# A change to a kernel

A Trainium2 kernel in raw Bass. Each change is traced through the code before it is run; then its result is given, and at the end why.

## The inputs

From the reference program:

~~~python
D_MODEL = 1024
BATCH = 1
SEQ = 512
DEPTH = 2
N_MIXERS = 2
CHUNK = 64
RMS_EPS = 1e-6
RWKV_HEAD = 64
RWKV_HEADS = D_MODEL // RWKV_HEAD
DECAY_LORA = max(32, int(round(1.8 * D_MODEL ** 0.5 / 32)) * 32)
A_LORA = max(32, int(round(1.8 * D_MODEL ** 0.5 / 32)) * 32)
GATE_LORA = max(32, int(round(0.6 * D_MODEL ** 0.8 / 32)) * 32)
GN_EPS = 64e-5
N_SHIFT_MIX = 6
SGU_BLOCK = 128
D_SGU = D_MODEL
SGU_GROUPS = 8
SGU_GROUP_DIM = D_SGU // SGU_GROUPS
LN_EPS = 1e-5
D_FF = -(-8 * D_MODEL // (3 * 256)) * 256
N_A = (DEPTH + 1) // N_MIXERS + (0 if N_MIXERS == 2 else 0)
N_B = DEPTH // N_MIXERS
DEPTH_2 = 1
D_MIX = D_MODEL
MLA_HEADS = 4
MLA_NOPE = 128
MLA_ROPE = 64
MLA_QK = MLA_NOPE + MLA_ROPE
MLA_V = 128
MLA_Q_LORA = 384
MLA_KV_LORA = 256
DIFF_HEADS = 4
DIFF_DQK = 64
DIFF_DV = 2 * DIFF_DQK
IN_MLA = MLA_Q_LORA + MLA_KV_LORA + MLA_ROPE
IN_DIFF_Q = DIFF_HEADS * 2 * DIFF_DQK
IN_DIFF_V = DIFF_HEADS * DIFF_DV
IN_COLS = IN_MLA + 2 * IN_DIFF_Q + IN_DIFF_V
def setup_inputs(seed=0):
    out = dict(first_inputs(seed))
    for name, value in second_inputs(seed + 1).items():
        if name != "x":
            out[name + "_2"] = value
    return out
def setup_inputs(seed=0):
    import zlib
    import numpy as np
    out = dict(_drawn_inputs(seed))
    spreads = {}
    factors = {'rwkv_w1': 2.992,
     'rwkv_w2': 2.965,
     'rwkv_gn_b': 2.947,
     'sgu_b_in': 4.106,
     'sgu_ln_b': 7.747,
     'ada_b_2': 8.0,
     'norm1_g_2': 8.0,
     'mla_q_lat_g_2': 8.0,
     'mla_w_q_up_2': 8.0,
     'mla_kv_lat_g_2': 8.0,
     'mla_w_kv_up_2': 5.291,
     'mla_q_g_2': 8.0,
     'mla_k_g_2': 8.0,
     'diff_q_g_2': 8.0,
     'diff_k_g_2': 8.0,
     'diff_lq1_2': 64.0,
     'diff_lk1_2': 64.0,
     'diff_lq2_2': 8.0,
     'diff_lk2_2': 8.0,
     'diff_subln_g_2': 8.0,
     'norm2_g_2': 8.0,
     'peer_w_q_2': 5.805,
     'peer_sub_keys_2': 5.794,
     'peer_u_2': 6.44,
     'peer_v_2': 5.791}
    for name, (base, spread) in spreads.items():
        noise = np.random.default_rng([zlib.crc32(name.encode()), seed]).standard_normal(out[name].shape)
        drawn = base * np.exp(spread * noise) if base else spread * noise
        out[name] = __import__('jax').numpy.asarray(drawn.astype(out[name].dtype))
    for name, factor in factors.items():
        out[name] = (out[name] * factor).astype(out[name].dtype)
    return out
~~~

## The kernel

This version passes the check below. Parts that the changes do not touch are left out, as marked.

~~~python
from contextlib import ExitStack
import numpy as np
import concourse.bass as bass
from concourse import mybir
F32 = mybir.dt.float32
R32 = mybir.dt.float32r
U8 = mybir.dt.uint8
U32 = mybir.dt.uint32
BF16 = mybir.dt.bfloat16
ALU = mybir.AluOpType
ACT = mybir.ActivationFunctionType
AX = mybir.AxisListType
T = 512
D = 1024
NT = T // 128
KD = D // 128
BASE = 16512
KB = 1024
AT_X, AT_RAW, AT_SPLIT, AT_PHASE, AT_CONST = 0, 16, 32, 56, 194
# ... lines 20 to 29 left out
        self.queue, self.at = queue, at
# ... lines 31 to 42 left out
class Queue:
# ... lines 44 to 52 left out
        before = self.done
        self.done = tok = Tok(self, len(self.items))
        self.items.append((fn, args, kw, waits, None))
        self.before = before
        return tok
    def dma(self, fn, out, in_, dsem, w=None):
        self(fn, out, in_, w=w)
        self.items[-1] = self.items[-1][:4] + (dsem.sem,)
        self.done = self.before
        dsem.value += 16
        return Landed(dsem.sem, dsem.value)
    def last(self):
        return self.done
# ... lines 66 to 70 left out
    def flush(self, eng):
        seen = {}
        for i, (fn, args, kw, waits, dsem) in enumerate(self.items):
            need = {}
            for t in waits:
                sem, value = (t.queue.sem, t.queue.rank[t.at]) if isinstance(t, Tok) else (t.sem, t.value)
# ... lines 77 to 87 left out
class Place:
    def __init__(self, ap, dsem=None):
        self.ap, self.dsem, self.busy, self.last = ap, dsem, False, []
    @property
    def free(self):
        return self.last
    @free.setter
    def free(self, toks):
        self.last, self.busy = toks, False
class Turns:
    def __init__(self, places):
        self.places, self.n = places, 0
    def get(self):
        p = self.places[self.n % len(self.places)]
        self.n += 1
        assert not p.busy
        p.busy = True
        return p
def program(nc, I, out, ctx, first="rwkv", last="peer"):
    def sem(name):
        return ctx.enter_context(nc.semaphore(name))
    M, SP = Queue(sem("s_pe")), Queue(sem("s_sp"))
    S, V, G = (Queue(sem(n), chained=True) for n in ("s_act", "s_dve", "s_pool"))
    pe, act, dve, pool, sp = nc.tensor, nc.scalar, nc.vector, nc.gpsimd, nc.sync
    def place(name, kb, shape, dt=F32):
        return nc.alloc_sbuf_tensor_at(name, shape, dt, offset=BASE + kb * KB)
    X = place("x_rows", AT_X, [128, 4, D])[:, :, :]
    raws = Turns([Place(place(f"raw{i}", AT_RAW + 4 * i, [128, 1024])[:, :], DmaSem(sem(f"s_w{i}")))
# ... lines 116 to 119 left out
    def f(kb, cols):
        if (kb, cols) not in views:
            views[kb, cols] = place(f"f{kb}_{cols}", AT_PHASE + kb, [128, cols])
        return views[kb, cols][:, :]
    def fF(kb, k=8):
        return f(kb, k * 512).rearrange("p (k t) -> p k t", k=k)
    def fT(kb):
        return f(kb, 4 * D).rearrange("p (t d) -> p t d", t=4)
    def pair(name, kb, k):
        return [place(f"{name}_{n}", AT_PHASE + kb + 2 * k * h, [128, k, 512], R32)[:, :, :]
                for h, n in enumerate("hl")]
    psum = Turns([Place(ctx.enter_context(nc.psum_tensor(f"bank{i}", [128, 512], F32))[:, :]) for i in range(8)])
# ... lines 132 to 137 left out
    ident = sb("ident", [128, 128])
# ... lines 139 to 142 left out
    gb0 = sb("gb0", [128, D])
    gb1 = sb("gb1", [128, D])
    small = sb("small", [128, 416])
# ... lines 146 to 150 left out
    s_m = DmaSem(sem("s_m"))
# ... lines 152 to 167 left out
    for v, vec in enumerate((VEC1, VEC2)):
        at = 0
# ... lines 170 to 178 left out
        b.free = [vec_ready]
    vec_ready = V(dve.tensor_copy, masks[:, :, :].rearrange("p a b -> p (a b)"), extra[:, 256:1536], w=c_all)
    extra_free = vec_ready
    def vec(name, k):
        v, at = stacks[name]
        return (vec1, vec2)[v][:, at + k:at + k + 1]
    def bcol(dst, vector, dsem, w):
        return SP.dma(sp.dma_start, dst, vector.partition_broadcast(128), dsem, w=w)
    turn = [0]
    def evac(out_, in_, w, scale=None):
        turn[0] += 1
        if turn[0] % 2:
            if scale is None:
                return S(act.copy, out_, in_, w=w)
            return S(act.activation, out_, in_, ACT.Copy, scale=scale, w=w)
        if scale is None:
            return V(dve.tensor_copy, out_, in_, w=w)
        return V(dve.tensor_scalar, out_, in_, scale, None, ALU.mult, w=w)
# ... lines 197 to 199 left out
    def plan(W, rows, n0, n1, split=True):
        groups = []
        for g0 in range(n0, n1, 512):
            gw = min(512, n1 - g0)
            per, k, group = 1024 // gw, 0, []
            while k < len(rows):
                kn = 1
                while kn < per and k + kn < len(rows) and rows[k][1] == 128 and rows[k + kn][1] == 128:
                    kn += 1
                group.append(len(chunks))
                chunks.append((W, rows, k, kn, g0, gw, split))
                k += kn
            groups.append((g0, gw, group))
        plans.append((rows, groups, split))
    def fetch():
        W, rows, k, kn, g0, gw, split = chunks[len(staged)]
        slot = raws.get()
        r0, rn = rows[k]
        dst = slot.ap[0:rn, 0:kn * gw].rearrange("p (k n) -> p k n", k=kn)
        src = W[r0:r0 + kn * rn, g0:g0 + gw].rearrange("(k p) n -> p k n", k=kn)
        here = SP.dma(sp.dma_start, dst, src, slot.dsem, w=slot.free)
        if not split:
            staged.append((dst, None, here, slot))
            return
        two = splits.get()
        hi, lo = [x[0:rn, 0:kn * gw].rearrange("p (k n) -> p k n", k=kn) for x in two.ap]
        th = S(act.copy, hi, dst, w=[here, two.free])
        tl = V(dve.tensor_tensor, lo, dst, hi.bitcast(F32), ALU.subtract, w=[th, here, two.free])
        slot.free = [th, tl]
        staged.append((hi, lo, [th, tl], two))
    def chunk(i):
# ... lines 231 to 237 stand in the diff
        nk = len(rows)
        n0 = groups[0][0]
        reads = {}
        for g0, gw, group in groups:
            cols = [(j, min(128, gw - j)) for j in range(0, gw, 128)] if kind == "F" else \
                [(j, 128) for j in range(0, 512, 128)]
            banks = [psum.get() for _ in cols]
            for c in group:
                hi, lo, here, slot = chunk(c)
                _, _, k0, kn, *_ = chunks[c]
                for k in range(k0, k0 + kn):
                    x = operand(k)
                    parts = [(hi, x[0]), (hi, x[1]), (lo, x[0])] if split else [(hi, x)]
                    toks = []
                    for (j, m), b in zip(cols, banks):
                        for n, (a, y) in enumerate(parts):
                            w = [here, deps(k), b.free if k == 0 else None]
                            fl = dict(start=k == 0 and n == 0, stop=k == nk - 1 and n == len(parts) - 1, w=w)
                            if kind == "F":
                                t = M(pe.matmul, b.ap[0:m, :], a[:, k - k0, j:j + m], y, **fl)
                            else:
                                t = M(pe.matmul, b.ap[:, 0:gw], y[:, j:j + 128], a[:, k - k0, :], **fl)
# ... lines 260 to 265 stand in the diff
                else:
                    b.free = flat(take(j // 128, g0, gw, b.ap[:, 0:gw], t))
            for _ in range(2):
                if later:
                    later.pop(0)()
        return reads
    def two_parts(src, parts, k, w, eng=None):
        th = S(act.copy, parts[0][:, k, :], src, w=w)
        return [th, V(dve.tensor_tensor, parts[1][:, k, :], src, parts[0][:, k, :].bitcast(F32), ALU.subtract,
                      w=[w, th])]
    def rows_of(n):
        return [(r, min(128, n - r)) for r in range(0, n, 128)]
    def rstd(cols, n, eps, w, view=None):
        c = small[:, cols] if view is None else view
        t = V(dve.tensor_scalar, c, c, 1.0 / n, eps, ALU.mult, ALU.add, w=w)
        t = S(act.sqrt, c, c, w=t)
        return V(dve.reciprocal, c, c, w=t)
    def rms_rows(src, n, junk, at, w):
        for tt in range(NT):
            t = S(act.activation, junk, src(tt), ACT.Square, accum_out=small[:, at + tt:at + tt + 1],
                  w=[w(tt) if callable(w) else w, ])
        return rstd(slice(at, at + NT), n, 1e-6, t)
    def to_fm(src, nft, dst, gain, w, take=None):
        out_ = []
        for ft in range(nft):
            b = psum.get()
            for tt in range(NT):
                t = M(pe.transpose, b.ap[:, tt * 128:(tt + 1) * 128], src(tt, ft), ident[:, :],
                      w=[b.free if tt == 0 else None, w(tt) if callable(w) else w])
            if take is not None:
                e = take(ft, b.ap, t)
            else:
                e = evac(dst(ft), b.ap, t, scale=gain(ft) if gain else None)
            b.free = flat(e)
            out_.append(e)
        return out_
    def split_take(dst, gain, shift=None, tmp=None, w=None):
        tw = [Place(x) for x in tmp] if tmp else None
        def take(ft, b, t):
            g = gain(ft) if gain else 1.0
            if shift is None:
                th = S(act.activation, dst[0][:, ft, :], b, ACT.Copy, scale=g, w=[t, w])
                return [th, V(dve.scalar_tensor_tensor, dst[1][:, ft, :], b, g, dst[0][:, ft, :].bitcast(F32),
                              ALU.mult, ALU.subtract, w=[t, th])]
            p = tw[ft % 2]
            e = V(dve.tensor_scalar, p.ap, b, g, shift(ft), ALU.mult, ALU.add, w=[t, p.free])
            p.free = two_parts(p.ap, dst, ft, [e, w])
            split_take.done[ft] = p.free
# ... lines 314 to 316 left out
    def norm_rows(x, tmp, w):
# ... lines 318 to 320 left out
    def norm_fm(x, tmp, dst, gain, w, shift=None, temps=None):
# ... lines 322 to 325 left out
    gb = {"free0": None, "free1": None}
# ... lines 327 to 330 left out
        for tt in range(NT):
# ... lines 332 to 341 left out
    def ffn(i, x_done):
# ... lines 343 to 346 left out
        hd = norm_fm(X, rows, h, lambda ft: vec(f"ng{i}2", ft), x_done)
        tmp = Turns([Place(f(120 + 2 * q, 512)) for q in range(8)])
        for p in tmp.places:
            p.free = [M.last()]
        ready, at = {}, {}
# ... lines 352 to 367 left out
        last = [ready[j] for j in range(nf)]
# ... lines 369 to 374 left out
    def rwkv_plan():
        W = I["rwkv_w_rkv"][0]
# ... lines 377 to 387 left out
    def rwkv(x_done):
        h, xx = fF(0), fF(16)
        xs = pair("mixed", 32, 8)
        r_, k_, ta, lw = fF(64), fF(80), fF(96), fF(112)
        v_ = fT(112)
# ... lines 393 to 395 left out
        hd = to_fm(lambda tt, ft: rows[:, tt, ft * 128:(ft + 1) * 128], KD, lambda ft: h[:, ft, :],
# ... lines 397 to 421 left out
        rt, kt, vt, wt, at, gt = {}, {}, {}, {}, {}, {}
# ... lines 423 to 429 left out
        def lora(i, width, mid):
# ... lines 431 to 436 left out
            md = {}
# ... lines 438 to 505 left out
        later.extend([lambda k=k: keys(k) for k in range(KD)])
# ... lines 507 to 514 left out
        md = lora(3, 64, ACT.Tanh)
        expand(64, md, fin_w)
        md = lora(4, 64, ACT.Copy)
# ... lines 518 to 520 left out
        md = lora(5, 160, ACT.Sigmoid)
# ... lines 522 to 560 left out
        free = [None, None]
# ... lines 562 to 565 left out
        for ch in range(4):
            cs = slice(ch * 128, (ch + 1) * 128)
            turn_bk(ch)
            for gp in range(2):
# ... lines 570 to 593 left out
                def turned(u, src, dst, w):
                    B, hv, hs = units[u]
                    b = psum.get()
                    for i in range(2):
                        t = M(pe.transpose, b.ap[:, i * 128:(i + 1) * 128], B[src][:, 2 * hv + i, :], ident[:, :],
                              w=[at_[u][src], b.free])
                    b.free = at_[u][dst] = S(act.copy, B[dst][:, hs, :], halves(b), w=[t, w])
# ... lines 601 to 663 left out
                if ch < 3:
                    b = psum.get()
                    for i, pf in enumerate(pairs):
# ... lines 667 to 672 left out
                        if ch:
                            t = M(pe.matmul, b.ap[:, o], ident[:, :], ST[:, pf, :], start=False, stop=True,
                                  skip_group_check=True)
                    bb = b.ap.rearrange("p (h x) -> p h x", h=4)
                    es = []
                    for q in range(2):
                        pr = slice(64 * q, 64 * q + 64)
# ... lines 680 to 693 left out
                def n1(steps=steps):
# ... lines 695 to 704 left out
                def n3(steps=steps, gc=gc, vo=vo, bo=bo, used=ufree):
# ... lines 706 to 708 left out
                    e2 = G(pool.tensor_tensor, v8, v8, bo, ALU.mult, w=[used, bonus_t])
# ... lines 710 to 739 left out
    def sgu(x_done):
# ... lines 741 to 743 left out
        hd = norm_fm(X, o, h, lambda ft: vec("ng10", ft), x_done)
# ... lines 745 to 756 left out
        for half in range(2):
# ... lines 758 to 772 left out
        bl = bcol(bb0, I["sgu_b_in"][0, D:2 * D], DmaSem(sem("s_bb")), start)
# ... lines 774 to 784 left out
        for tt in range(NT):
            e0 = V(dve.bn_stats, st[:, tt, 0:6], v[:, tt, 0:512], w=vd[tt, 0])
            e1 = V(dve.bn_stats, st[:, tt, 6:12], v[:, tt, 512:1024], w=vd[tt, 512])
# ... lines 788 to 792 left out
        for tt in range(NT):
# ... lines 794 to 799 left out
        for g in range(8):
            b = psum.get()
            for tt in range(NT):
                oc = b.ap[:, tt * 128:(tt + 1) * 128]
                M(pe.matmul, oc, one, bsr[:, g * 128:(g + 1) * 128], start=True, stop=False, w=[b.free, l0, o1],
                  skip_group_check=True)
# ... lines 806 to 810 left out
        od = [[] for _ in range(NT)]
        def take_o(tt, n0, n, b, t):
            e = evac(o[:, tt, n0:n0 + n], b, t)
            od[tt].append(e)
            return e
        gemm("T", lambda k: (us2[0][:, k, :], us2[1][:, k, :]), take_o, lambda k: us[k])
        return post_add(o, f(0, D), lambda tt: [od[tt], M.last()], I["norm_gains"][1, 1], x_done)
    mod = small[:, 256:304]
    def ada_plan():
        for g in range(12):
            plan(I["ada_w_2"][0], rows_of(D), g * 512, g * 512 + 512, split=False)
    def ada_units():
        sc = small[:, 240:248]
        _, at = stacks["c"]
        e0 = S(act.activation, sc, vec2[:, at:at + 8], ACT.Silu, w=vec_ready)
        _, ab = stacks["adab"]
        ends = []
        def piece(g):
            b = psum.get()
            _, groups, _ = plans[taken[0]]
            taken[0] += 1
            for c in groups[0][2]:
                w_, _, here, slot = chunk(c)
                _, _, k0, kn, *_ = chunks[c]
                for k in range(kn):
                    for j in range(4):
                        first_one = k0 + k + j == 0
                        t = M(pe.matmul, b.ap[:, j:j + 1], w_[:, k, j * 128:(j + 1) * 128],
                              sc[:, k0 + k:k0 + k + 1], start=first_one, stop=k0 + k == 7, w=[here, e0, b.free],
                              skip_group_check=True)
                slot.free = [t]
            e = V(dve.tensor_tensor, mod[:, 4 * g:4 * g + 4], b.ap[:, 0:4], vec2[:, ab + 4 * g:ab + 4 * g + 4],
                  ALU.add, w=t)
            b.free = [e]
            ends.append(e)
            if g == 11:
                for at_, col, name in ((304, 8, "n1"), (312, 32, "n2")):
                    a = stacks[name][1]
                    ends.append(V(dve.scalar_tensor_tensor, small[:, at_:at_ + 8], mod[:, col:col + 8], 1.0,
                                  vec2[:, a:a + 8], ALU.add, ALU.mult, w=ends))
        return [lambda g=g: piece(g) for g in range(12)], ends
    def gate_rows(dst, col, w):
        out_ = []
        for hf in range(2):
            b = psum.get()
            for i in range(4):
                k = hf * 4 + i
                t = M(pe.matmul, b.ap[:, i * 128:(i + 1) * 128], mod[:, col + k:col + k + 1].to_broadcast([128, 128]),
                      ident[:, :], start=True, stop=True, w=[w, b.free])
            e = V(dve.tensor_copy, dst[:, hf * 512:(hf + 1) * 512], b.ap, w=t)
            b.free = [e]
# ... lines 862 to 868 stand in the diff
    def attn(x_done, md):
        hF = pair("attnh", 0, 8)
        x2 = [x_done, md]
        hd = norm_fm(X, fT(32), hF, lambda ft: small[:, 304 + ft:305 + ft], x2, shift=lambda ft: mod[:, ft:ft + 1],
                     temps=[f(134, 512), f(136, 512)])
# ... lines 874 to 886 stand in the diff
        gq, gk, gm, gmk = (tl[:, 256 + 64 * i:320 + 64 * i] for i in range(4))
        lam = tl[:, 512:768]
        ls = tl[:, 768:776]
        SP.dma(sp.dma_start, cosr, I["k_cos"].rearrange("(t p) n -> p t n", p=128), s_m, w=start)
        SP.dma(sp.dma_start, sinr, I["k_sin"].rearrange("(t p) n -> p t n", p=128), s_m, w=start)
        for dst, src in ((gq, I["diff_q_g_2"][0]), (gk, I["diff_k_g_2"][0]), (gm, I["mla_q_g_2"][0, 128:192]),
                         (gmk, I["mla_k_g_2"][0, 128:192]), (lam[:, 0:64], I["diff_lq1_2"][0]),
# ... lines 894 to 912 stand in the diff
        ln = []
        for tt in range(NT):
# ... lines 915 to 920 stand in the diff
                   split_take(l3, lambda ft: vec("qlat", ft), w=pj_end))
        kd = to_fm(lambda tt, ft: pj[:, tt, 384 + ft * 128:384 + (ft + 1) * 128], 2, None, None,
                   lambda tt: ln[tt], split_take(l2, lambda ft: vec("kvlat", ft), w=pj_end))
        qt_ = f(71, 4 * 768).rearrange("p (t n) -> p t n", t=4)
        kv = fT(87)
        td = [[] for _ in range(NT)]
        def take_q(tt, n0, n, b, t):
            e = evac(qt_[:, tt, n0:n0 + n], b, [t, start])
            td[tt].append(e)
            return e
        def take_kv(tt, n0, n, b, t):
            e = evac(kv[:, tt, n0:n0 + n], b, [t, start])
            td[tt].append(e)
# ... lines 934 to 1098 stand in the diff
            e = V(dve.tensor_tensor, tmp[:, tt, n0:n0 + n], b, gb0[:, n0:n0 + n], ALU.mult, w=[t, g1, fence])
            xn[tt].append(V(dve.tensor_tensor, X[:, tt, n0:n0 + n], X[:, tt, n0:n0 + n], tmp[:, tt, n0:n0 + n],
                            ALU.add, w=[e, x_done]))
            return e
        gemm("T", lambda k: (mF[0][:, k, :], mF[1][:, k, :]), take_x, lambda k: mt[k])
        gb["free0"] = xn[-1]
        return [t for x in xn for t in x]
    def peer_plan():
        plan(I["peer_w_q_2"][0], rows_of(D), 0, 2048)
    def peer(x_done, md):
        hF = pair("peerh", 0, 8)
        hd = norm_fm(X, fT(32), hF, lambda ft: small[:, 312 + ft:313 + ft], [x_done, md],
                     shift=lambda ft: mod[:, 24 + ft:25 + ft], temps=[f(134, 512), f(136, 512)])
        start = [M.last(), hd, x_done]
        g2 = gate_rows(gb1[:, :], 40, [md, gb["free1"]])
        qF = fF(32, 16)
        kn_ = f(64, 2048).rearrange("p (s d) -> p s d", s=16)
        kT = f(72, 2048).rearrange("p (s n) -> p s n", s=16)
        kl = SP.dma(sp.dma_start, kn_, I["peer_sub_keys_2"][0].rearrange("h s n d -> n (h s) d"), s_m, w=start)
        kd = []
        for g in range(4):
            b = psum.get()
            for i in range(4):
                t = M(pe.transpose, b.ap[:, i * 128:(i + 1) * 128], kn_[:, g * 4 + i, :], ident[:, :],
                      w=[kl, b.free])
            e = evac(kT[:, g * 4:g * 4 + 4, :], b.ap.rearrange("p (a b) -> p a b", a=4), t)
# ... lines 1125 to 1127 left out
        def take_q(j, m, b, t):
            qd[j] = evac(qF[:, j, :], b, [t, start])
            return qd[j]
        gemm("F", lambda k: (hF[0][:, k, :], hF[1][:, k, :]), take_q, lambda k: hd[k])
# ... lines 1132 to 1142 left out
        fa, fb = take(128), take(128)
# ... lines 1144 to 1147 left out
        iot = gb0[:, 0:128]
        iob = gb0[:, 0:16]
        trs = [gb0[:, 144 + i * 128:272 + i * 128] for i in range(3)]
# ... lines 1151 to 1162 left out
        Eu = Turns([Place(place(f"eu{q}", AT_RAW + 4 * q, [128, 1024])[:, :], DmaSem(sem(f"s_eu{q}")))
# ... lines 1164 to 1166 left out
        Eg = Turns([Place(place(f"eg{q}", AT_RAW + 28 + 2 * q, [128, 512])[:, :], DmaSem(sem(f"s_eg{q}")))
# ... lines 1168 to 1172 left out
        def turn_rows(u, ul, tb):
            es = []
            for hf in range(2):
# ... lines 1176 to 1182 left out
                e2 = V(dve.tensor_tensor, tb.ap[1][:, hs], b.ap, tb.ap[0][:, hs].bitcast(F32), ALU.subtract,
# ... lines 1184 to 1199 left out
        def early_load(j):
            u = Eu.get()
            early[j] = [u, SP.dma(sp.dma_start, u.ap, Ud[:, j, :], u.dsem, w=u.free)]
        def early_turn(j):
            tb = Et.get()
            early[j] = [tb, turn_rows(*early[j], tb)]
        def early_unit(j):
# ... lines 1207 to 1212 left out
            g.free = [G.dma(pool.dma_start, Ad[j], g.ap, g.dsem, w=e)]
# ... lines 1214 to 1225 left out
        for tt in range(NT):
# ... lines 1227 to 1253 left out
            for h in range(8):
                ch = cand[:, h * 256:(h + 1) * 256]
                c3 = ch.rearrange("p (a b) -> p a b", a=16)
                b_ = V(dve.tensor_tensor, c3, s4[:, h, 0, :].unsqueeze(2).to_broadcast([128, 16, 16]),
# ... lines 1258 to 1260 left out
                b_ = V(dve.max, m0, ch, w=b_)
                b_ = V(dve.max_index, i0, m0, ch, w=b_)
                b_ = V(dve.match_replace, ch, m0, ch, -3.0e38, w=b_)
                b_ = V(dve.max, m1, ch, w=b_)
# ... lines 1265 to 1269 left out
            x1 = V(dve.tensor_single_scalar, au, fpu, 4, ALU.logical_shift_right, w=fr[-1])
            x2 = V(dve.tensor_single_scalar, bu, fpu, 15, ALU.bitwise_and, w=fr[-1])
            x1 = V(dve.tensor_copy, fa, au, w=x1)
# ... lines 1273 to 1275 left out
            for src, half, dst, xw in ((fa, 0, ii, x1), (fb, 1, jj, x2)):
                s3 = src.rearrange("p (h k) -> p h k", h=8)
                for h in range(8):
                    c3 = cand[:, h * 256:(h + 1) * 256].rearrange("p (k a) -> p k a", k=16)
                    e1 = V(dve.tensor_tensor, c3, s3[:, h, :].unsqueeze(2).to_broadcast([128, 16, 16]),
                           iob.unsqueeze(1).to_broadcast([128, 16, 16]), ALU.is_equal, w=[e, xw, it])
                    e1 = V(dve.tensor_tensor, c3, c3, f4[:, h, half, :].unsqueeze(1).to_broadcast([128, 16, 16]),
# ... lines 1283 to 1328 left out
        fence = [written, awritten, M.last(), V.last(), S.last(), G.last(), start]
        NG = 64
        def slots(kb, n, name, cols):
            return Turns([Place(f(kb + q * cols // 256, cols), DmaSem(sem(f"{name}{q}"))) for q in range(n)])
# ... lines 1333 to 1362 left out
        def loads(g):
# ... lines 1364 to 1369 left out
            for x in range(2):
                if 2 * g < NEARLY:
                    u = gl.get()
                    us.append((u, SP.dma(sp.dma_start, u.ap, Ad[2 * g + x], u.dsem, w=u.free)))
                else:
                    u = Ub.get()
                    us.append((u, SP.dma(sp.dma_start, u.ap, Ud[:, 2 * g + x, :], u.dsem, w=u.free)))
                v = Vb.get()
                vl = SP.dma(sp.dma_start, v.ap, Vd[:, 2 * g + x, :], v.dsem, w=v.free)
# ... lines 1379 to 1417 left out
        for tt in range(NT):
# ... lines 1419 to 1427 left out
    md = "attn" in run or "peer" in run
# ... lines 1429 to 1437 left out
        core_work, md = ada_units()
# ... lines 1439 to 1453 left out
    SP(sp.nop, w=od)
# ... lines 1455 to 1506 left out
~~~

## The check

Each version is built for the chip and then run in the instruction-level simulator with its race detector on. The run must end, and the outputs must be finite and agree with the reference within bounds. A version can fail by a data race, a semaphore race, a deadlock, NaN or inf, wrong values, a read of memory that it has not written, or a refusal by the build. The simulator fills memory that was never written with NaN and refuses most reads of bytes that still belong to an earlier tile.

## Change 1, to the kernel above

~~~diff
--- before.py
+++ after.py
@@ -231,7 +231,7 @@
         while len(staged) < min(i + 1 + AHEAD, len(chunks)):
             fetch()
         return staged[i]
-    later = []
+    later, beside = [], []
     def gemm(kind, operand, take, deps):
         rows, groups, split = plans[taken[0]]
         taken[0] += 1
@@ -260,6 +260,8 @@
                         toks.append(t)
                     reads[k] = t
                 slot.free = [t]
+                if beside:
+                    beside.pop(0)()
             for (j, m), b, t in zip(cols, banks, toks):
                 if kind == "F":
                     b.free = flat(take((g0 - n0 + j) // 128, m, b.ap[0:m, :], t))
@@ -862,7 +864,8 @@
             out_.append(e)
         return out_
     def attn_plan():
-        plan(I["w_in_2"][0], rows_of(D), 0, 2240)
+        for n0, n1 in ((512, 1536), (0, 512), (1536, 2048), (2048, 2240)):
+            plan(I["w_in_2"][0], rows_of(D), n0, n1)
         plan(I["mla_w_q_up_2"][0], rows_of(384), 0, 768)
         plan(I["mla_w_kv_up_2"][0], rows_of(256), 0, 1024)
         plan(I["w_out_2"][0], rows_of(D), 0, D)
@@ -874,13 +877,6 @@
         start = M.last()
         pj = f(32, 4 * 2240).rearrange("p (t n) -> p t n", t=4)
         pd = [[] for _ in range(NT)]
-        def take_p(tt, n0, n, b, t):
-            e = evac(pj[:, tt, n0:n0 + n], b, [t, start])
-            pd[tt].append(e)
-            return e
-        gemm("T", lambda k: (hF[0][:, k, :], hF[1][:, k, :]), take_p, lambda k: hd[k])
-        pj_end = M.last()
-        lat2 = pair("lats", 0, 5)
         tl = f(67, 1024)
         cosr = tl[:, 0:128].rearrange("p (t n) -> p t n", t=4)
         sinr = tl[:, 128:256].rearrange("p (t n) -> p t n", t=4)
@@ -894,19 +890,46 @@
                          (lam[:, 64:128], I["diff_lk1_2"][0]), (lam[:, 128:192], I["diff_lq2_2"][0]),
                          (lam[:, 192:256], I["diff_lk2_2"][0])):
             ml = SP.dma(sp.dma_start, dst, src.partition_broadcast(128), s_m, w=start)
-        e = V(dve.tensor_tensor, lam[:, 0:64], lam[:, 0:64], lam[:, 64:128], ALU.mult, w=ml)
-        e2 = V(dve.tensor_tensor, lam[:, 128:192], lam[:, 128:192], lam[:, 192:256], ALU.mult, w=ml)
-        e = V(dve.reduce_sum, ls[:, 0:1], lam[:, 0:64], AX.X, w=e)
-        e2 = V(dve.reduce_sum, ls[:, 1:2], lam[:, 128:192], AX.X, w=e2)
-        e = S(act.activation, ls[:, 0:2], ls[:, 0:2], ACT.Exp, w=[e, e2])
-        e = V(dve.tensor_tensor, ls[:, 2:3], ls[:, 1:2], ls[:, 0:1], ALU.subtract, w=e)
-        lam_t = V(dve.tensor_scalar, ls[:, 2:3], ls[:, 2:3], -0.2, None, ALU.add, w=e)
-        wk = f(119, 4096)
-        junk = wk[:, 0:1024]
+        wk, wm = f(119, 4096), f(103, 4096)
         rs = small[:, 320:416].rearrange("p (t n) -> p t n", t=4)
+        rd = small[:, 0:64].rearrange("p (t n) -> p t n", t=4)
+        def take_p(tt, n0, n, b, t):
+            e = evac(pj[:, tt, n0:n0 + n], b, [t, start])
+            pd[tt].append(e)
+            return e
+        def in_proj():
+            return gemm("T", lambda k: (hF[0][:, k, :], hF[1][:, k, :]), take_p, lambda k: hd[k])
+        def bc(v_, n, m):
+            return v_.unsqueeze(2).to_broadcast([128, n, m])
+        def rope(v_, n, tt, r_, g_, tmp, w):
+            e = V(dve.tensor_tensor, v_, v_, bc(r_, n, 64), ALU.mult, w=w)
+            e = V(dve.tensor_tensor, v_, v_, g_.unsqueeze(1).to_broadcast([128, n, 64]), ALU.mult, w=[e, ml])
+            c1 = cosr[:, tt].unsqueeze(1).to_broadcast([128, n, 32])
+            s1 = sinr[:, tt].unsqueeze(1).to_broadcast([128, n, 32])
+            ta, tb = (tmp[:, 256 * i:256 * i + n * 32].rearrange("p (s n) -> p s n", s=n) for i in range(2))
+            x1, x2_ = v_[:, :, 0:32], v_[:, :, 32:64]
+            pa = V(dve.tensor_tensor, ta, x2_, s1, ALU.mult, w=e)
+            pb = V(dve.tensor_tensor, tb, x1, s1, ALU.mult, w=e)
+            pc = V(dve.tensor_tensor, x1, x1, c1, ALU.mult, w=pb)
+            pd_ = V(dve.tensor_tensor, x2_, x2_, c1, ALU.mult, w=pa)
+            return [V(dve.tensor_tensor, x1, x1, ta, ALU.subtract, w=pc),
+                    V(dve.tensor_tensor, x2_, x2_, tb, ALU.add, w=pd_)]
+        roped = {}
+        def rope_diff(tt, half):
+            v_ = pj[:, tt, 704 + 512 * half:1216 + 512 * half].rearrange("p (s n) -> p s n", s=8)
+            jd = wk[:, 512 * half:512 * half + 512].rearrange("p (s n) -> p s n", s=8)
+            r_ = rd[:, tt, 8 * half:8 * half + 8]
+            e = S(act.activation, jd, v_, ACT.Square, w=[pd[tt], start])
+            e = V(dve.tensor_reduce, r_, jd, AX.X, ALU.add, w=e)
+            e = rstd(None, 64, 1e-6, e, view=r_)
+            roped[tt, half] = rope(v_, 8, tt, r_, (gq, gk)[half], wk[:, 1024:1536], e)
+        in_proj()
+        beside.extend([lambda tt=tt: rope_diff(tt, 0) for tt in range(NT)])
+        in_proj()
+        junk = wm[:, 0:1024]
         for tt in range(NT):
-            e = S(act.activation, junk[:, 0:384], pj[:, tt, 0:384], ACT.Square, accum_out=rs[:, tt, 0:1],
-                  w=[pd[tt], start])
+            S(act.activation, junk[:, 0:384], pj[:, tt, 0:384], ACT.Square, accum_out=rs[:, tt, 0:1],
+              w=[pd[tt], start])
             e2 = S(act.activation, junk[:, 384:640], pj[:, tt, 384:640], ACT.Square, accum_out=rs[:, tt, 1:2], w=None)
         e = rstd(None, 384, 1e-6, e2, view=rs[:, :, 0])
         e2 = rstd(None, 256, 1e-6, e2, view=rs[:, :, 1])
@@ -915,6 +938,11 @@
             a = V(dve.tensor_scalar, pj[:, tt, 0:384], pj[:, tt, 0:384], rs[:, tt, 0:1], None, ALU.mult, w=[e, e2])
             a2 = V(dve.tensor_scalar, pj[:, tt, 384:640], pj[:, tt, 384:640], rs[:, tt, 1:2], None, ALU.mult, w=e2)
             ln.append([a, a2])
+        in_proj()
+        beside.extend([lambda tt=tt: rope_diff(tt, 1) for tt in range(NT)])
+        in_proj()
+        pj_end = M.last()
+        lat2 = pair("lats", 0, 5)
         l3 = [x[:, 0:3, :] for x in lat2]
         l2 = [x[:, 3:5, :] for x in lat2]
         qd = to_fm(lambda tt, ft: pj[:, tt, ft * 128:(ft + 1) * 128], 3, None, None, lambda tt: [ln[tt], start],
@@ -934,165 +962,180 @@
             return e
         gemm("T", lambda k: (l3[0][:, k, :], l3[1][:, k, :]), take_q, lambda k: qd[k])
         gemm("T", lambda k: (l2[0][:, k, :], l2[1][:, k, :]), take_kv, lambda k: kd[k])
-        rd = small[:, 0:64].rearrange("p (t n) -> p t n", t=4)
-        fin = []
-        for tt in range(NT):
-            q4 = qt_[:, tt, :].rearrange("p (h n) -> p h n", h=4)
-            k4 = kv[:, tt, :].rearrange("p (h n) -> p h n", h=4)
-            jq = junk[:, 0:768].rearrange("p (h n) -> p h n", h=4)
-            jk = wk[:, 768:1792].rearrange("p (h n) -> p h n", h=4)
-            jd = wk[:, 1792:2816 + 64]
-            e = S(act.activation, jq, q4, ACT.Square, w=[td[tt], fin])
-            e1 = S(act.activation, jk, k4, ACT.Square, w=None)
-            e2 = S(act.activation, jd, pj[:, tt, 640:1728], ACT.Square, w=None)
-            r0 = V(dve.tensor_reduce, rs[:, tt, 0:4], jq[:, :, 0:128], AX.X, ALU.add, w=[e, ln])
-            r1 = V(dve.tensor_reduce, rs[:, tt, 4:8], jq[:, :, 128:192], AX.X, ALU.add, w=e)
-            r2 = V(dve.tensor_reduce, rs[:, tt, 8:12], jk[:, :, 0:128], AX.X, ALU.add, w=e1)
-            r3 = V(dve.tensor_reduce, rs[:, tt, 12:13], jd[:, 0:64], AX.X, ALU.add, w=e2)
-            r4 = V(dve.tensor_reduce, rd[:, tt, :], jd[:, 64:1088].rearrange("p (s n) -> p s n", s=16), AX.X,
-                   ALU.add, w=e2)
-            a = rstd(None, 128, 1e-6, [r0], view=rs[:, tt, 0:4])
-            b_ = rstd(None, 64, 1e-6, [r1], view=rs[:, tt, 4:8])
-            c_ = rstd(None, 128, 1e-6, [r2], view=rs[:, tt, 8:12])
-            d_ = rstd(None, 64, 1e-6, [r3], view=rs[:, tt, 12:13])
-            f_ = rstd(None, 64, 1e-6, [r4], view=rd[:, tt, :])
-            def bc(v_, n, m):
-                return v_.unsqueeze(2).to_broadcast([128, n, m])
-            m = [V(dve.tensor_tensor, q4[:, :, 0:128], q4[:, :, 0:128], bc(rs[:, tt, 0:4], 4, 128), ALU.mult, w=a),
-                 V(dve.tensor_tensor, k4[:, :, 0:128], k4[:, :, 0:128], bc(rs[:, tt, 8:12], 4, 128), ALU.mult, w=c_)]
-            d16 = pj[:, tt, 704:1728].rearrange("p (s n) -> p s n", s=16)
-            kp = pj[:, tt, 640:704].rearrange("p (s n) -> p s n", s=1)
-            segs = [(q4[:, :, 128:192], 4, rs[:, tt, 4:8], gm, b_), (kp, 1, rs[:, tt, 12:13], gmk, d_),
-                    (d16[:, 0:8], 8, rd[:, tt, 0:8], gq, f_), (d16[:, 8:16], 8, rd[:, tt, 8:16], gk, f_)]
-            for v_, n, r_, g_, wt_ in segs:
-                e = V(dve.tensor_tensor, v_, v_, bc(r_, n, 64), ALU.mult, w=wt_)
-                e = V(dve.tensor_tensor, v_, v_, g_.unsqueeze(1).to_broadcast([128, n, 64]), ALU.mult, w=[e, ml])
-                c1 = cosr[:, tt].unsqueeze(1).to_broadcast([128, n, 32])
-                s1 = sinr[:, tt].unsqueeze(1).to_broadcast([128, n, 32])
-                ta = wk[:, 2880:2880 + n * 32].rearrange("p (s n) -> p s n", s=n)
-                tb = wk[:, 3136:3136 + n * 32].rearrange("p (s n) -> p s n", s=n)
-                tc = wk[:, 3392:3392 + n * 32].rearrange("p (s n) -> p s n", s=n)
-                x1, x2_ = v_[:, :, 0:32], v_[:, :, 32:64]
-                pa = V(dve.tensor_tensor, ta, x2_, s1, ALU.mult, w=[e, fin])
-                pb = V(dve.tensor_tensor, tb, x1, s1, ALU.mult, w=e)
-                pc = V(dve.tensor_tensor, x1, x1, c1, ALU.mult, w=pb)
-                pd_ = V(dve.tensor_tensor, x2_, x2_, c1, ALU.mult, w=pa)
-                fa = V(dve.tensor_tensor, x1, x1, ta, ALU.subtract, w=pc)
-                fb = V(dve.tensor_tensor, x2_, x2_, tb, ALU.add, w=pd_)
-                fin = [fa, fb]
-                m += fin
-            fin = m + [e2]
+        while beside:
+            beside.pop(0)()
+        lat = M.last()
+        e = V(dve.tensor_tensor, lam[:, 0:64], lam[:, 0:64], lam[:, 64:128], ALU.mult, w=ml)
+        e2 = V(dve.tensor_tensor, lam[:, 128:192], lam[:, 128:192], lam[:, 192:256], ALU.mult, w=ml)
+        e = V(dve.reduce_sum, ls[:, 0:1], lam[:, 0:64], AX.X, w=e)
+        e2 = V(dve.reduce_sum, ls[:, 1:2], lam[:, 128:192], AX.X, w=e2)
+        e = S(act.activation, ls[:, 0:2], ls[:, 0:2], ACT.Exp, w=[e, e2])
+        e = V(dve.tensor_tensor, ls[:, 2:3], ls[:, 1:2], ls[:, 0:1], ALU.subtract, w=e)
+        lam_t = V(dve.tensor_scalar, ls[:, 2:3], ls[:, 2:3], -0.2, None, ALU.add, w=e)
+        dqk = fF(119)
+        roped_all = list(roped.values())
+        dd = to_fm(lambda tt, ft: pj[:, tt, 704 + ft * 128:832 + ft * 128], 8, lambda ft: dqk[:, ft, :], None,
+                   roped_all)
+        negm = f(26, 128)
+        nm = SP.dma(sp.dma_start, negm, I["k_negm"], s_m, w=lat)
         qn, kn_ = fF(103, 4), fF(111, 4)
         qp = fF(16, 4)
         kpe = f(24, 512)
-        dqk = fF(119)
-        lat = M.last()
-        d1 = to_fm(lambda tt, ft: qt_[:, tt, ft * 192:ft * 192 + 128], 4, lambda ft: qn[:, ft, :],
-                   lambda ft: vec("qg", 0), [fin, lat])
-        d2 = to_fm(lambda tt, ft: kv[:, tt, ft * 256:ft * 256 + 128], 4, lambda ft: kn_[:, ft, :],
-                   lambda ft: vec("kg", 0), fin)
-        d3 = to_fm(lambda tt, ft: pj[:, tt, 704 + ft * 128:832 + ft * 128], 8, lambda ft: dqk[:, ft, :], None, fin)
-        d4 = []
-        for hh in range(5):
-            b = psum.get()
-            for tt in range(NT):
-                src = qt_[:, tt, hh * 192 + 128:hh * 192 + 192] if hh < 4 else pj[:, tt, 640:704]
-                t = M(pe.transpose, b.ap[0:64, tt * 128:(tt + 1) * 128], src, ident[:, :], w=[fin, b.free])
-            e = evac((qp[0:64, hh, :] if hh < 4 else kpe[0:64, :]), b.ap[0:64, :], t)
-            b.free = [e]
-            d4.append(e)
-        ready = [d1, d2, d3, d4]
-        cmt = M.last()
-        negm = f(26, 128)
-        nm = SP.dma(sp.dma_start, negm, I["k_negm"], s_m, w=lat)
         mixed_ = fT(0)
-        ptm = [f(71 + 2 * i, 512) for i in range(8)]
-        pp = Turns([Place(ptm[i]) for i in range(4)])
-        pt = Turns([Place(ptm[4 + i]) for i in range(3)])
+        mla = []
+        normed = []
+        def norm_mla(tt):
+            q4 = qt_[:, tt, :].rearrange("p (h n) -> p h n", h=4)
+            k4 = kv[:, tt, :].rearrange("p (h n) -> p h n", h=4)
+            kp = pj[:, tt, 640:704].rearrange("p (s n) -> p s n", s=1)
+            jq = wm[:, 0:768].rearrange("p (h n) -> p h n", h=4)
+            jk = wm[:, 768:1280].rearrange("p (h n) -> p h n", h=4)
+            jp = wm[:, 1280:1344]
+            e = S(act.activation, jq, q4, ACT.Square, w=[td[tt], normed[-1:]])
+            e1 = S(act.activation, jk, k4[:, :, 0:128], ACT.Square, w=None)
+            e2 = S(act.activation, jp, pj[:, tt, 640:704], ACT.Square, accum_out=rs[:, tt, 12:13], w=None)
+            r0 = V(dve.tensor_reduce, rs[:, tt, 0:4], jq[:, :, 0:128], AX.X, ALU.add, w=[e, ln])
+            r1 = V(dve.tensor_reduce, rs[:, tt, 4:8], jq[:, :, 128:192], AX.X, ALU.add, w=e)
+            r2 = V(dve.tensor_reduce, rs[:, tt, 8:12], jk, AX.X, ALU.add, w=e1)
+            h1 = V(dve.tensor_scalar, rs[:, tt, 0:4], rs[:, tt, 0:4], 0.5, None, ALU.mult, w=[r0, r1, r2])
+            h2 = V(dve.tensor_scalar, rs[:, tt, 8:12], rs[:, tt, 8:12], 0.5, None, ALU.mult, w=h1)
+            a = rstd(None, 64, 1e-6, [h1, h2, e2], view=rs[:, tt, 0:13])
+            m = [V(dve.tensor_tensor, q4[:, :, 0:128], q4[:, :, 0:128], bc(rs[:, tt, 0:4], 4, 128), ALU.mult, w=a),
+                 V(dve.tensor_tensor, k4[:, :, 0:128], k4[:, :, 0:128], bc(rs[:, tt, 8:12], 4, 128), ALU.mult, w=a)]
+            m += rope(q4[:, :, 128:192], 4, tt, rs[:, tt, 4:8], gm, wm[:, 1536:2048], a)
+            m += rope(kp, 1, tt, rs[:, tt, 12:13], gmk, wm[:, 2048:2560], a)
+            normed.append([m, e2])
+        def turn_mla():
+            c1 = to_fm(lambda tt, ft: qt_[:, tt, ft * 192:ft * 192 + 128], 4, lambda ft: qn[:, ft, :],
+                       lambda ft: vec("qg", 0), [normed, lat])
+            c2 = to_fm(lambda tt, ft: kv[:, tt, ft * 256:ft * 256 + 128], 4, lambda ft: kn_[:, ft, :],
+                       lambda ft: vec("kg", 0), [normed])
+            mla.extend([c1, c2])
+            for hh in range(5):
+                b = psum.get()
+                for tt in range(NT):
+                    src = qt_[:, tt, hh * 192 + 128:hh * 192 + 192] if hh < 4 else pj[:, tt, 640:704]
+                    t = M(pe.transpose, b.ap[0:64, tt * 128:(tt + 1) * 128], src, ident[:, :],
+                          w=[normed, lat, b.free])
+                e = evac((qp[0:64, hh, :] if hh < 4 else kpe[0:64, :]), b.ap[0:64, :], t)
+                b.free = [e]
+                mla.append(e)
+        gf = [gb["free0"], gb["free1"]]
+        ptm = [f(83, 512), f(85, 512), f(28, 512), f(30, 512), gb0[:, 0:512], gb0[:, 512:1024]]
+        pp = Turns([Place(x) for x in ptm])
+        pt = Turns([Place(x) for x in (f(135, 512), gb1[:, 0:512], gb1[:, 512:1024])])
         for p in pp.places + pt.places:
-            p.free = [cmt]
-        col = [0]
+            p.free = [lat, gf]
         st_ = small[:, 0:64]
+        ss = small[:, 224:240]
         md_ = []
-        def softmax(terms, qt, n, scale, base, extra_w):
+        def softmax(terms, qt, n, scale, base, w):
             b = psum.get()
             for i, (l_, r__) in enumerate(terms):
                 M(pe.matmul, b.ap[:, 0:n], l_[:, qt * 128:(qt + 1) * 128], r__[:, 0:n], start=i == 0, stop=False,
-                  w=[b.free, ready, lam_t], skip_group_check=True)
+                  w=[b.free, w], skip_group_check=True)
             t = M(pe.matmul, b.ap[:, n - 128:n], ident[:, :], negm, start=False, stop=True, w=nm,
                   skip_group_check=True)
-            e = V(dve.reduce_max, st_[:, base:base + 1], b.ap[:, 0:n], AX.X, w=[t, extra_w])
+            e = V(dve.reduce_max, st_[:, base:base + 1], b.ap[:, 0:n], AX.X, w=[t, uses[base // 4]])
             e = V(dve.tensor_scalar, st_[:, base + 1:base + 2], st_[:, base:base + 1], -scale, None, ALU.mult, w=e)
             p = pp.get()
             e = S(act.activation, p.ap[:, 0:n], b.ap[:, 0:n], ACT.Exp, bias=st_[:, base + 1:base + 2], scale=scale,
                   accum_out=st_[:, base + 2:base + 3], w=[e, p.free])
             b.free = [e]
-            e = V(dve.reciprocal, st_[:, base + 2:base + 3], st_[:, base + 2:base + 3], w=e)
             return p, e
-        uses = [None] * 16
-        def pv(p, n, w, vsrc, qt):
+        uses = [roped_all] * 16
+        def turned(p, n, w):
             b = psum.get()
-            nb_ = n // 128
-            for j in range(nb_):
+            for j in range(n // 128):
                 t = M(pe.transpose, b.ap[:, j * 128:(j + 1) * 128], p.ap[:, j * 128:(j + 1) * 128], ident[:, :],
                       w=[w, b.free])
             p.free = [t]
             q = pt.get()
             e = evac(q.ap[:, 0:n], b.ap[:, 0:n], [t, q.free])
             b.free = [e]
+            return q, e
+        def pv(q, n, w, vsrc):
             b = psum.get()
+            nb_ = n // 128
             for j in range(nb_):
                 t = M(pe.matmul, b.ap[:, 0:128], q.ap[:, j * 128:(j + 1) * 128], vsrc(j), start=j == 0,
-                      stop=j == nb_ - 1, w=[e, b.free])
+                      stop=j == nb_ - 1, w=[w, b.free])
             q.free = [t]
             return b, t
-        n_use = 0
+        n_use = [0]
+        def slot():
+            n_use[0] += 1
+            return (n_use[0] - 1) % 16
+        def mla_unit(qt, hh):
+            n, u = (qt + 1) * 128, slot()
+            base = 4 * u
+            p, e = softmax([(qn[:, hh, :], kn_[:, hh, :]), (qp[0:64, hh, :], kpe[0:64, :])], qt, n, 192 ** -0.5,
+                           base, mla)
+            r = V(dve.reciprocal, st_[:, base + 2:base + 3], st_[:, base + 2:base + 3], w=e)
+            yield
+            q, e = turned(p, n, e)
+            yield
+            b, t = pv(q, n, e, lambda j: kv[:, j, hh * 256 + 128:hh * 256 + 256])
+            e = V(dve.tensor_scalar, mixed_[:, qt, hh * 128:(hh + 1) * 128], b.ap[:, 0:128],
+                  st_[:, base + 2:base + 3], None, ALU.mult, w=[t, r])
+            b.free = [e]
+            md_.append(e)
+            uses[u] = e
+        def diff_unit(qt, hh):
+            n, ps = (qt + 1) * 128, []
+            for s in range(2):
+                u = slot()
+                pr = slice(64 * s, 64 * s + 64)
+                p, e = softmax([(dqk[pr, hh, :], dqk[pr, 4 + hh, :])], qt, n, 64 ** -0.5, 4 * u, dd)
+                ps.append((p, e, 4 * u, u))
+            yield
+            (p1, e1, b1, u1), (p2, e2, b2, u2) = ps
+            s1 = st_[:, b1 + 2:b1 + 3]
+            r1 = V(dve.reciprocal, st_[:, b1 + 3:b1 + 4], s1, w=e1)
+            r = V(dve.reciprocal, st_[:, b2 + 3:b2 + 4], st_[:, b2 + 2:b2 + 3], w=e2)
+            r = V(dve.tensor_scalar, st_[:, b2 + 3:b2 + 4], st_[:, b2 + 3:b2 + 4], s1, ls[:, 2:3], ALU.mult,
+                  ALU.mult, w=[r, lam_t])
+            e = V(dve.scalar_tensor_tensor, p1.ap[:, 0:n], p2.ap[:, 0:n], st_[:, b2 + 3:b2 + 4], p1.ap[:, 0:n],
+                  ALU.mult, ALU.add, w=r)
+            p2.free = [e]
+            yield
+            q, e = turned(p1, n, e)
+            yield
+            b, t = pv(q, n, e, lambda j: pj[:, j, 1728 + hh * 128:1856 + hh * 128])
+            mo = mixed_[:, qt, 512 + hh * 128:640 + hh * 128]
+            e = V(dve.tensor_scalar, mo, b.ap[:, 0:128], st_[:, b1 + 3:b1 + 4], None, ALU.mult, w=[t, r1])
+            b.free = [e]
+            uses[u1] = uses[u2] = e
+            k = 4 * qt + hh
+            sq.append(S(act.activation, f(137, 128), mo, ACT.Square, accum_out=ss[:, k:k + 1], w=[e, lat]))
+        sq = []
+        todo = [diff_unit(qt, hh) for qt in range(NT) for hh in range(4)]
+        todo += [mla_unit(qt, hh) for qt in range(NT) for hh in range(4)]
+        going, at = [], 0
+        for step in range(len(todo) + 4):
+            if step in (1, 3, 5, 7):
+                norm_mla((step - 1) // 2)
+            if step == 12:
+                turn_mla()
+            if step < len(todo):
+                going.append(todo[step])
+            for u in going[::-1]:
+                if next(u, 0) == 0:
+                    going.remove(u)
+        assert not going
+        gb["free1"] = [M.last(), md_]
+        e = rstd(None, 128, 1e-6, sq, view=ss)
         for qt in range(NT):
-            n = (qt + 1) * 128
             for hh in range(4):
-                base = 4 * (n_use % 8)
-                p, e = softmax([(qn[:, hh, :], kn_[:, hh, :]), (qp[0:64, hh, :], kpe[0:64, :])], qt, n, 192 ** -0.5,
-                               base, uses[n_use % 8])
-                b, t = pv(p, n, e, lambda j: kv[:, j, hh * 256 + 128:hh * 256 + 256], qt)
-                e = V(dve.tensor_scalar, mixed_[:, qt, hh * 128:(hh + 1) * 128], b.ap[:, 0:128],
-                      st_[:, base + 2:base + 3], None, ALU.mult, w=[t, pj_end])
-                b.free = [e]
-                md_.append(e)
-                uses[n_use % 8] = e
-                n_use += 1
-        for qt in range(NT):
-            n = (qt + 1) * 128
-            for hh in range(4):
-                ps = []
-                for s in range(2):
-                    base = 4 * (n_use % 8)
-                    pr = slice(64 * s, 64 * s + 64)
-                    p, e = softmax([(dqk[pr, hh, :], dqk[pr, 4 + hh, :])], qt, n, 64 ** -0.5, base,
-                                   uses[n_use % 8])
-                    ps.append((p, e, base, n_use % 8))
-                    n_use += 1
-                (p1, e1, b1, u1), (p2, e2, b2, u2) = ps
-                e1 = V(dve.tensor_scalar, p1.ap[:, 0:n], p1.ap[:, 0:n], st_[:, b1 + 2:b1 + 3], None, ALU.mult, w=e1)
-                e2 = V(dve.tensor_scalar, p2.ap[:, 0:n], p2.ap[:, 0:n], st_[:, b2 + 2:b2 + 3], ls[:, 2:3], ALU.mult,
-                       ALU.mult, w=e2)
-                e1 = V(dve.tensor_tensor, p1.ap[:, 0:n], p1.ap[:, 0:n], p2.ap[:, 0:n], ALU.add, w=[e1, e2])
-                p2.free = [e1]
-                b, t = pv(p1, n, e1, lambda j: pj[:, j, 1728 + hh * 128:1856 + hh * 128], qt)
                 mo = mixed_[:, qt, 512 + hh * 128:640 + hh * 128]
-                e = V(dve.tensor_copy, mo, b.ap[:, 0:128], w=[t, pj_end])
-                b.free = [e]
-                e = S(act.activation, ptm[7][:, 0:128], mo, ACT.Square, accum_out=st_[:, b1 + 3:b1 + 4],
-                      w=[e, cmt])
-                e = rstd(None, 128, 1e-6, e, view=st_[:, b1 + 3:b1 + 4])
-                e = V(dve.tensor_scalar, mo, mo, st_[:, b1 + 3:b1 + 4], 0.8, ALU.mult, ALU.mult, w=e)
-                uses[u1] = uses[u2] = e
-                md_.append(e)
+                md_.append(V(dve.tensor_scalar, mo, mo, ss[:, 4 * qt + hh:4 * qt + hh + 1], 0.8, ALU.mult, ALU.mult,
+                             w=e))
         fence = [M.last(), md_]
         mF = pair("attno", 103, 8)
         gain8 = vec("subln", 0)
         mt = to_fm(lambda tt, ft: mixed_[:, tt, ft * 128:(ft + 1) * 128], 8, None, None, fence,
                    split_take(mF, lambda ft: gain8 if ft >= 4 else 1.0, w=fence))
-        g1 = gate_rows(gb0[:, :], 16, [md, gb["free0"]])
+        g1 = gate_rows(gb0[:, :], 16, [md, fence])
         xn = [[] for _ in range(NT)]
         tmp = fT(87)
         def take_x(tt, n0, n, b, t):
~~~

### Trace

1. Hunks in order.
- `later, beside = [], []`: a second list of closures.
- `gemm`: after each weight chunk, one `beside` closure is emitted.
- `attn_plan`: one plan over columns 0..2240 becomes four: (512,1536), (0,512), (1536,2048), (2048,2240).
- `attn` head: the single projection, `pj_end` and `lat2` move later. `wm` at phase KB 103 and `rd` in `small[0:64]` are now defined early. `rope_diff` is new.
- Middle: four `in_proj()` calls with `beside` filled twice. The lambda scalars are computed later.
- Attention: `dqk` is turned first, `norm_mla` and `turn_mla` run inside the unit pipeline, and probabilities sit in six `pp` and three `pt` places, `gb0`/`gb1` among them. 16 statistic slots; `ss = small[:, 224:240]`.
- Tail: one rstd over `ss`, and `gate_rows(gb0...)` waits on `fence`.

2. Plans against consumption. Four plans are followed by the q, kv and out plans; four `in_proj()` calls and three gemms consume them in that order. `take(j // 128, g0, gw, ...)` passes an absolute column, so `pj[:, tt, n0:n0 + n]` lands correctly. For the 192-wide plan, `per = 1024 // 192 = 5`, giving chunks of 5 and 3 rows; 5*192 = 960 elements fit the 1024-wide slot.

3. Do the `beside` units see their columns? Half 0 reads 704:1216, all inside plan 1 (512..1536). Plan 2 has four chunks, so tt 0..3 are popped there, after plan 1's takes. Half 1 reads 1216:1728, from plans 1 and 3. Plan 4 has two chunks (tt 0, 1), and the q_up gemm has 2+1 chunks (tt 2, 3). `while beside` catches any remainder. Each Square waits `pd[tt]`, holding the needed evacuations. The latent Squares read 0:640 after plans 1 and 2. All columns are present.

4. Is `wk[0:512]` rewritten by ScalarE for tt=1 while VectorE still reduces tt=0? The rstd of tt=0 has a ScalarE `sqrt` waiting on a VectorE `tensor_scalar` issued after the reduce, and both queues are built `chained=True`. The tt=1 Square follows that sqrt, so it is ordered. Rope temporaries `wk[1024:1536]` are VectorE only. In `rope`, `pc` overwrites x1 after `pb` read it, and `pd_` overwrites x2 after `pa`.

5. Space in phase KB: pj 32..67, tl 67..71, qt_ 71..83, kv 87..103, wm 103..119, wk/dqk 119..135. The places take 83..87, 28..32 and 135..137; the Square junk takes 137..137.5. negm is 26..26.5, kpe 24..26, qp 16..24, mixed_ 0..16, lat2 0..20. lat2 overlays hF, but `split_take(..., w=pj_end)` waits for the last projection matmul. mixed_ and qp overlay lat2, whose readers end at `lat`; their writers wait on later PE tokens, and the Trainium skill's TensorE page says matmuls complete in program order. dqk overlays wk: its transposes wait `roped_all`, the end of every wk use. Place 28..32 overlays hF low, and its `free` holds `lat`.

6. qn/kn_ at 103..119 overlay wm, used by `norm_mla` at steps 1, 3, 5, 7. `turn_mla` at step 12 transposes with `normed` in its waits, and its evacuations follow those transposes. Between tiles, `normed[-1:]` holds the jq Square until the previous reduces are done.

7. The shared rstd: sums over 128 elements are halved, then divided by 64, which equals /128. Columns 4:8 and 12 hold 64-element sums. All of 0:13 is written: 0:4, 4:8 and 8:12 by reduces, 12 by `accum_out`. `a` waits h1, h2 and e2, so nothing unwritten is read.

8. `going[::-1]` runs the newest unit first. Are places free? At step s, diff unit s takes pp gets 2s and 2s+1. Those places belonged to unit s-3, whose p2 was freed at s-2 and p1 at s-1. Six places exactly suffice. At step 16 the MLA unit takes get 32, place 2, previously get 26 (unit 13 p1), freed at step 15. Step 18 takes get 34, previously 28 (unit 14 p1), freed at 16.

9. The three pt places: at step 17 unit 14 holds get 14, unit 16 takes get 15 (place 0, freed by unit 12 at step 15), and unit 15 takes get 16 (place 1, freed by unit 13 at step 16). Unit 14 then frees place 2, and step 18 uses it for get 17. The last unit, 31, ends at step 33 of 36. Neither `assert not p.busy` nor `assert not going` fires. No PSUM bank is held across a yield.

10. Statistic slots: two per step of 16 repeat after eight steps, while a unit ends at s+3. `uses[base // 4]` is waited by the reduce_max. The first round overlays `rd`, and `uses = [roped_all] * 16` covers that.

11. Algebra: p1 + p2*(s1*ls/s2), then times 1/s1, equals p1/s1 + ls*p2/s2. `s1` stays raw in b1+2 while its reciprocal goes to b1+3. `r` waits `lam_t`, and p2 is freed by the combining op. Diff outputs are squared, then scaled after `rstd(..., sq, view=ss)`; `fence` is built after that.

12. Could an `ml` wait on `s_m` be met by negm's increments? negm's DMA waits `lat`. Before `lat`, PE waited on VectorE split work emitted after `rope_diff(0,0)`, which itself waited `ml`. All earlier increments have therefore landed before negm is issued, so the count is unambiguous.

13. V columns 1728:2240 of pj: plan 4's evacuations are not in the roped tokens of tt 0 and 1. PE later waits on newer ScalarE and VectorE tokens (the latent splits' `th` and `scalar_tensor_tensor`), and both queues are chained, so the pv matmuls follow those writes.

14. `gb0`/`gb1` as scratch: places wait `gf`. The later gate write waits `fence`, which has M.last(). gb1's next writer waits `gb["free1"] = [M.last(), md_]`. Where the two entries are set before `attn`, and who owned `small[224:240]`, is left out. Operands: the scalar_tensor_tensor inputs are both SBUF from partition 0, so the quadrant hang the Trainium skill's VectorE page describes does not arise.

15. Every wait names an already emitted token, so no cycle forms. Nothing found reaches a failure. The riskiest new access is the reuse of the six probability places, gb0 among them, closed by `p.free = [t]` in `turned`, `p2.free = [e]` in `diff_unit` and `p.free = [lat, gf]`. The remaining doubt is the unseen ownership of gb1 and small[224:240]. The forecast is a pass.

Verdict before the run: it passes the check (chance of passing: 85 in 100).

### Result

The version passed the check.

## Why change 1 passed

A near version failed with a data race:

~~~text
RaceCondition: Single-core race (core 0)
READ(f83_512_135) without proper synchronization with prior op WRITE(f83_512_135) which is Activation instruction #1178, but this READ is only synchronized with Activation instructions through #1177.
Prior Instruction I-24222 : ACT Activation wait:S[s_act]>=1177 out=[dt.float32@f83_512_135_set:[[512, 128], [1, 128]], dt.float32@small_67_set+233:[[416, 128], [1, 1]]] in=[dt.float32@f0_4096_69_set+2688:[[4096, 128], [1, 128]], 0, 1, 0] func=ActivationFunctionType.Square  update:S[s_act]++1
[cut]
~~~

From that version to this one:

~~~diff
--- before.py
+++ after.py
@@ -1108,6 +1108,5 @@
             uses[u1] = uses[u2] = e
             k = 4 * qt + hh
-            sq.append(S(act.activation, wm[:, 3072 + 128 * (k % 8):3200 + 128 * (k % 8)] if not mla else
-                        f(83, 512)[:, 0:128], mo, ACT.Square, accum_out=ss[:, k:k + 1], w=[e, sq[-8:]]))
+            sq.append(S(act.activation, f(137, 128), mo, ACT.Square, accum_out=ss[:, k:k + 1], w=[e, lat]))
         sq = []
         todo = [diff_unit(qt, hh) for qt in range(NT) for hh in range(4)]
~~~

The easiest place to break is the scratch output of the Square that closes each `diff_unit`. Here it writes `f(137, 128)`, phase KB 137 to 137.5. The `pp` places lie at 83, 85, 28, 30 and in `gb0`; the nearest `pt` place, `f(135, 512)`, ends at 137. No read of `f(137, 128)` is printed. Its bytes fall in the earlier temporary `f(136, 512)` from `norm_fm`, and `lat` in `w=[e, lat]` puts the write after that use.

The near version sent the junk to `f(83, 512)[:, 0:128]` once `mla` was filled. That is `ptm[0]`, a live probability place. In the message, `small_67_set+233` is `ss` column 9 and input offset 2688 is qt 2, hh 1: unit 9, which ends at step 12, just after `turn_mla()`. In that step unit 12 runs first and takes get 24, place 0, for its exponentials; unit 9's Square (#1178) is emitted afterwards. The unordered READ is likely unit 12's `scalar_tensor_tensor` at step 13, which waits for its own exponentials and not for #1178. The message does not name the reader.

The rule comes from the message and code: a read must be ordered behind the last write of its bytes. Junk over unread probabilities would also give wrong values; not run on a chip.

The trace in hindsight. The forecast was right. Step 5 decided it by giving the Square junk its own bytes, "137..137.5", and step 8 by showing the six probability places just suffice. Step 5 did not note that `f(136, 512)` had earlier covered 137 to 137.5, which `lat` orders. Step 15 named the place reuse as riskiest, but not an outside writer to a place. Steps 4 and 13 rested on `chained=True`, whose code in `Queue` is left out. The pass settles step 14's open doubt, `gb1` and `small[224:240]`, for the simulator only.

To carry over. When a software pipeline rotates buffers, check every scratch output with an unused result against the places live in that same step: it needs bytes that hold nothing still to be read, for example bytes outside the rotation or a place taken by its own turn (`get()`, then set `free` to its token); its first write must be ordered behind the earlier owner of those bytes, and their next owner behind the scratch write.
